# Attention bias staging: a fourth bias buffer in the FFN gain tile, and a later load of the second FFN gain

A Trainium2 kernel in raw Bass, reviewed for correctness before it was run.

## The reference

~~~python
import jax, jax.numpy as jnp
from jax import lax
import numpy as np
D_MODEL = 1024
BATCH = 1
SEQ = 512
DEPTH = 2
DEC_BATCH = 1
DEC_SEQ = 32
PAST_LEN = 128
CHUNK = 64
N_MIXERS = 2
N_POOL_LAYERS = (DEPTH + 1) // 2
N_ATTN_LAYERS = DEPTH // 2
POOL_WINDOWS = (2, 4, 8, 16)
N_POOL_GROUPS = 4
POOL_GROUP = D_MODEL // N_POOL_GROUPS
POOL_HIST = max(POOL_WINDOWS) - 1
N_HEADS = 16
HEAD_DIM = D_MODEL // N_HEADS
LEFT_CHUNKS = 8
BAND_CHUNKS = LEFT_CHUNKS + 1
REL_MAX = 256
N_REL = CHUNK + REL_MAX
N_GROUPS = 4
EXPERTS_PER_GROUP = 8
N_EXPERTS = N_GROUPS * EXPERTS_PER_GROUP
TOP_K = 2
D_EXPERT = D_MODEL // 2
MOE_BLOCK = 128
EPS = 1e-6
kernel_name = "streaming_pool_bandattn_hmoe"
f32 = jnp.float32
def rms_norm(x, g):
    xf = x.astype(f32)
    y = xf * lax.rsqrt(jnp.mean(xf * xf, axis=-1, keepdims=True) + EPS)
    return (y * g.astype(f32)).astype(x.dtype)
def pool_mix(h, hist, pos0, w_pool, pool_scale):
    B, L, D = h.shape
    ext = jnp.concatenate([hist.astype(h.dtype), h], axis=1)
    cs = jnp.cumsum(ext.astype(f32), axis=1)
    cs = jnp.concatenate([jnp.zeros((B, 1, D), f32), cs], axis=1)
    end = cs[:, POOL_HIST + 1:]
    pos = pos0 + jnp.arange(L, dtype=jnp.int32)
    outs = []
    for g, w in enumerate(POOL_WINDOWS):
        sl = slice(g * POOL_GROUP, (g + 1) * POOL_GROUP)
        start = cs[:, POOL_HIST + 1 - w: POOL_HIST + 1 - w + L, sl]
        cnt = jnp.minimum(pos + 1, w).astype(f32)[None, :, None]
        outs.append((end[..., sl] - start) / cnt)
    pooled = jnp.stack(outs, axis=2)
    delta = pooled - h.reshape(B, L, N_POOL_GROUPS, POOL_GROUP).astype(f32)
    y = jnp.einsum('blgc,gcd->blgd', delta, w_pool.astype(f32)).reshape(B, L, D)
    y = (y * pool_scale.astype(f32)).astype(h.dtype)
    return y, ext[:, -POOL_HIST:]
def attn_project(h, w_qkv, q_gain, k_gain):
    B, L, _ = h.shape
    qkv = jnp.einsum('bld,de->ble', h, w_qkv).reshape(B, L, 3, N_HEADS, HEAD_DIM)
    q = rms_norm(qkv[:, :, 0], q_gain)
    k = rms_norm(qkv[:, :, 1], k_gain)
    v = qkv[:, :, 2]
    return q, k, v
def band_attention(q, k, v, qpos, kpos, rel_bias):
    qc = qpos[:, :, None] // CHUNK
    kc = kpos[:, None, :] // CHUNK
    visible = (kpos[:, None, :] >= 0) & (kc <= qc) & (qc - kc <= LEFT_CHUNKS)
    rel = qpos[:, :, None] - kpos[:, None, :]
    idx = jnp.clip(rel, -(CHUNK - 1), REL_MAX) + (CHUNK - 1)
    bias = jnp.moveaxis(rel_bias[:, idx], 0, 1).astype(f32)
    s = jnp.einsum('bnqhd,bnkhd->bnhqk', q.astype(f32), k.astype(f32)) * (HEAD_DIM ** -0.5) + bias[None]
    s = jnp.where(visible[None, :, None], s, -1e30)
    p = jax.nn.softmax(s, axis=-1)
    return jnp.einsum('bnhqk,bnkhd->bnqhd', p, v.astype(f32)).astype(q.dtype)
def attn_prompt(h, w_qkv, w_o, q_gain, k_gain, rel_bias):
    B, S, D = h.shape
    q, k, v = attn_project(h, w_qkv, q_gain, k_gain)
    nc = S // CHUNK
    pad = LEFT_CHUNKS * CHUNK
    def band(t):
        tp = jnp.pad(t, ((0, 0), (pad, 0), (0, 0), (0, 0))).reshape(B, nc + LEFT_CHUNKS, CHUNK, N_HEADS, HEAD_DIM)
        return jnp.stack([tp[:, j:j + nc] for j in range(BAND_CHUNKS)], axis=2).reshape(
            B, nc, BAND_CHUNKS * CHUNK, N_HEADS, HEAD_DIM)
    qpos = jnp.arange(S, dtype=jnp.int32).reshape(nc, CHUNK)
    kpos = (jnp.arange(nc, dtype=jnp.int32)[:, None] * CHUNK - pad) + jnp.arange(BAND_CHUNKS * CHUNK, dtype=jnp.int32)[None, :]
    o = band_attention(q.reshape(B, nc, CHUNK, N_HEADS, HEAD_DIM), band(k), band(v), qpos, kpos, rel_bias)
    y = jnp.einsum('bse,ed->bsd', o.reshape(B, S, D), w_o)
    keep = min(LEFT_CHUNKS * CHUNK, S)
    return y, k[:, S - keep:], v[:, S - keep:]
def attn_sample(h, cache_k, cache_v, w_qkv, w_o, q_gain, k_gain, rel_bias):
    B, L, D = h.shape
    q, k, v = attn_project(h, w_qkv, q_gain, k_gain)
    keep = cache_k.shape[1]
    kk = jnp.concatenate([cache_k.astype(k.dtype), k], axis=1)[:, None]
    vv = jnp.concatenate([cache_v.astype(v.dtype), v], axis=1)[:, None]
    qpos = (PAST_LEN + jnp.arange(L, dtype=jnp.int32))[None]
    kpos = (PAST_LEN - keep + jnp.arange(keep + L, dtype=jnp.int32))[None]
    o = band_attention(q[:, None], kk, vv, qpos, kpos, rel_bias)
    y = jnp.einsum('bse,ed->bsd', o.reshape(B, L, D), w_o)
    return y, k, v
def hier_moe(x, w_r1, b_r1, w_r2, b_r2, w_gate, w_up, w_down):
    B, L, D = x.shape
    xt = x.reshape(-1, D)
    T = xt.shape[0]
    logit1 = (xt @ w_r1).astype(f32) + b_r1.astype(f32)
    p1 = jax.nn.softmax(logit1, axis=-1)
    grp = jnp.argmax(logit1, axis=-1)
    p_grp = jnp.max(p1, axis=-1, keepdims=True)
    logit2_all = jnp.einsum('td,gde->tge', xt, w_r2).astype(f32) + b_r2.astype(f32)
    logit2 = jnp.einsum('tg,tge->te', jax.nn.one_hot(grp, N_GROUPS, dtype=f32), logit2_all)
    p2 = jax.nn.softmax(logit2, axis=-1)
    top_p, top_e = lax.top_k(p2, TOP_K)
    gates = p_grp * top_p / jnp.sum(top_p, axis=-1, keepdims=True)
    expert = grp[:, None].astype(jnp.int32) * EXPERTS_PER_GROUP + top_e.astype(jnp.int32)
    A = T * TOP_K
    n_blocks = -(-A // MOE_BLOCK) + N_EXPERTS
    P = n_blocks * MOE_BLOCK
    flat_e = expert.reshape(-1)
    flat_tok = jnp.repeat(jnp.arange(T, dtype=jnp.int32), TOP_K)
    flat_g = gates.reshape(-1)
    order = jnp.argsort(flat_e)
    se, stok, sg = flat_e[order], flat_tok[order], flat_g[order]
    counts = jnp.bincount(flat_e, length=N_EXPERTS).astype(jnp.int32)
    start = jnp.cumsum(counts) - counts
    pcounts = (counts + MOE_BLOCK - 1) // MOE_BLOCK * MOE_BLOCK
    pend = jnp.cumsum(pcounts)
    pstart = pend - pcounts
    dest = pstart[se] + (jnp.arange(A, dtype=jnp.int32) - start[se])
    row_tok = jnp.full((P,), T, jnp.int32).at[dest].set(stok)
    row_gate = jnp.zeros((P,), f32).at[dest].set(sg)
    blk_expert = jnp.minimum(jnp.searchsorted(pend, jnp.arange(n_blocks, dtype=jnp.int32) * MOE_BLOCK, side='right'),
                             N_EXPERTS - 1).astype(jnp.int32)
    xpad = jnp.concatenate([xt, jnp.zeros((1, D), xt.dtype)], axis=0)
    def run_block(args):
        tok, e = args
        xb = xpad[tok]
        hidden = jax.nn.silu(xb @ w_gate[e]) * (xb @ w_up[e])
        return hidden @ w_down[e]
    yb = lax.map(run_block, (row_tok.reshape(n_blocks, MOE_BLOCK), blk_expert))
    y = jax.ops.segment_sum(yb.reshape(P, D).astype(f32) * row_gate[:, None], row_tok, num_segments=T + 1)[:T]
    return y.reshape(B, L, D).astype(x.dtype)
def setup_inputs(seed: int = 0) -> dict:
    key = jax.random.key(seed)
    ks = jax.random.split(key, 24)
    def nrm(k, shape, scale):
        return scale * jax.random.normal(k, shape, f32)
    kv_keep = min(LEFT_CHUNKS * CHUNK, PAST_LEN)
    return {
        "x_prompt": nrm(ks[0], (BATCH, SEQ, D_MODEL), 1.0),
        "x_sample": nrm(ks[1], (DEC_BATCH, DEC_SEQ, D_MODEL), 1.0),
        "cache_pool": nrm(ks[2], (N_POOL_LAYERS, DEC_BATCH, POOL_HIST, D_MODEL), 1.0),
        "cache_k": nrm(ks[3], (N_ATTN_LAYERS, DEC_BATCH, kv_keep, N_HEADS, HEAD_DIM), 1.0),
        "cache_v": nrm(ks[4], (N_ATTN_LAYERS, DEC_BATCH, kv_keep, N_HEADS, HEAD_DIM), 1.0),
        "norm_mix": 1.0 + nrm(ks[5], (DEPTH, D_MODEL), 0.02),
        "norm_ffn": 1.0 + nrm(ks[6], (DEPTH, D_MODEL), 0.02),
        "pool_w": nrm(ks[7], (N_POOL_LAYERS, N_POOL_GROUPS, POOL_GROUP, POOL_GROUP), POOL_GROUP ** -0.5),
        "pool_scale": 0.3 + nrm(ks[8], (N_POOL_LAYERS, D_MODEL), 0.05),
        "attn_w_qkv": nrm(ks[9], (N_ATTN_LAYERS, D_MODEL, 3 * D_MODEL), D_MODEL ** -0.5),
        "attn_w_o": nrm(ks[10], (N_ATTN_LAYERS, D_MODEL, D_MODEL), D_MODEL ** -0.5),
        "attn_q_gain": 1.0 + nrm(ks[11], (N_ATTN_LAYERS, HEAD_DIM), 0.02),
        "attn_k_gain": 1.0 + nrm(ks[12], (N_ATTN_LAYERS, HEAD_DIM), 0.02),
        "attn_rel_bias": nrm(ks[13], (N_ATTN_LAYERS, N_HEADS, N_REL), 0.1),
        "moe_w_r1": nrm(ks[14], (DEPTH, D_MODEL, N_GROUPS), D_MODEL ** -0.5),
        "moe_b_r1": nrm(ks[15], (DEPTH, N_GROUPS), 0.01),
        "moe_w_r2": nrm(ks[16], (DEPTH, N_GROUPS, D_MODEL, EXPERTS_PER_GROUP), D_MODEL ** -0.5),
        "moe_b_r2": nrm(ks[17], (DEPTH, N_GROUPS, EXPERTS_PER_GROUP), 0.01),
        "moe_w_gate": nrm(ks[18], (DEPTH, N_EXPERTS, D_MODEL, D_EXPERT), D_MODEL ** -0.5),
        "moe_w_up": nrm(ks[19], (DEPTH, N_EXPERTS, D_MODEL, D_EXPERT), D_MODEL ** -0.5),
        "moe_w_down": nrm(ks[20], (DEPTH, N_EXPERTS, D_EXPERT, D_MODEL), D_EXPERT ** -0.5),
    }
def reference(x_prompt, x_sample, cache_pool, cache_k, cache_v, norm_mix, norm_ffn, pool_w, pool_scale,
              attn_w_qkv, attn_w_o, attn_q_gain, attn_k_gain, attn_rel_bias,
              moe_w_r1, moe_b_r1, moe_w_r2, moe_b_r2, moe_w_gate, moe_w_up, moe_w_down):
    xp, xs = x_prompt, x_sample
    pool_new_p, pool_new_s, k_new_p, v_new_p, k_new_s, v_new_s = [], [], [], [], [], []
    for i in range(DEPTH):
        hp = rms_norm(xp, norm_mix[i])
        hs = rms_norm(xs, norm_mix[i])
        if i % N_MIXERS == 0:
            a = i // N_MIXERS
            zero_hist = jnp.zeros((hp.shape[0], POOL_HIST, D_MODEL), hp.dtype)
            yp, stp = pool_mix(hp, zero_hist, 0, pool_w[a], pool_scale[a])
            ys, sts = pool_mix(hs, cache_pool[a], PAST_LEN, pool_w[a], pool_scale[a])
            pool_new_p.append(stp)
            pool_new_s.append(sts)
        else:
            a = i // N_MIXERS
            yp, kp, vp = attn_prompt(hp, attn_w_qkv[a], attn_w_o[a], attn_q_gain[a], attn_k_gain[a], attn_rel_bias[a])
            ys, ks_, vs_ = attn_sample(hs, cache_k[a], cache_v[a], attn_w_qkv[a], attn_w_o[a],
                                       attn_q_gain[a], attn_k_gain[a], attn_rel_bias[a])
            k_new_p.append(kp)
            v_new_p.append(vp)
            k_new_s.append(ks_)
            v_new_s.append(vs_)
        xp = xp + yp
        xs = xs + ys
        moe_args = (moe_w_r1[i], moe_b_r1[i], moe_w_r2[i], moe_b_r2[i], moe_w_gate[i], moe_w_up[i], moe_w_down[i])
        xp = xp + hier_moe(rms_norm(xp, norm_ffn[i]), *moe_args)
        xs = xs + hier_moe(rms_norm(xs, norm_ffn[i]), *moe_args)
    state_pool_prompt = jnp.stack(pool_new_p, axis=0)
    state_pool_sample = jnp.stack(pool_new_s, axis=0)
    k_prompt = jnp.stack(k_new_p, axis=0)
    v_prompt = jnp.stack(v_new_p, axis=0)
    k_sample = jnp.stack(k_new_s, axis=0)
    v_sample = jnp.stack(v_new_s, axis=0)
    return (xp, xs, state_pool_prompt, state_pool_sample, k_prompt, v_prompt, k_sample, v_sample)
_drawn_inputs = setup_inputs
def setup_inputs(seed=0):
    import zlib
    import numpy as np
    out = dict(_drawn_inputs(seed))
    spreads = {}
    factors = {'attn_q_gain': 6.623, 'attn_k_gain': 3.13, 'moe_b_r1': 3.589, 'attn_rel_bias': 2.718}
    for name, (base, spread) in spreads.items():
        noise = np.random.default_rng([zlib.crc32(name.encode()), seed]).standard_normal(out[name].shape)
        drawn = base * np.exp(spread * noise) if base else spread * noise
        out[name] = __import__('jax').numpy.asarray(drawn.astype(out[name].dtype))
    for name, factor in factors.items():
        out[name] = (out[name] * factor).astype(out[name].dtype)
    return out
~~~

## The kernel before

This version passed the check below.

Parts that the change does not touch are left out, as marked.

~~~python
from contextlib import ExitStack
import numpy as np
import concourse.bass as bass
from concourse import mybir
P = 128
F32 = mybir.dt.float32
F32R = mybir.dt.float32r
I32 = mybir.dt.int32
ALU = mybir.AluOpType
ACT = mybir.ActivationFunctionType
AX = mybir.AxisListType
EPS = 1e-6
POOL_WINDOWS = (2, 4, 8, 16)
HIST = max(POOL_WINDOWS) - 1
HALO = 16
BLK = 64
NEG = -1e30
PAD = 4096.0
CHUNK = 64
REL_MAX = 256
def shape_constants(T, NT, NB, NEXP, EPG, NG):
    cols, parts = {}, []
    SS = T - (NT - 1) * P
    def put(name, a):
        a = np.asarray(a, np.float32)
        if a.ndim == 1:
            a = np.broadcast_to(a, (P, a.size))
        a = a.reshape(P, -1)
        at = sum(x.shape[1] for x in parts)
# ... lines 30 to 63 left out
def encoder(nc, A, O, cols):
    S, D = A["x_prompt"].shape[1:]
    SS = A["x_sample"].shape[1]
    T = S + SS
    NT = -(-T // P)
    ROWS = [P] * (NT - 1) + [SS]
    assert S == (NT - 1) * P and SS == 32 and T == S + SS
    KT = D // P
    NH, HD = A["cache_k"].shape[3:]
    PAIRS = NH // 2
    KEEP = A["cache_k"].shape[2]
    L, NEXP, _, FE = A["moe_w_gate"].shape
    FT = FE // P
    NG = A["moe_w_r1"].shape[2]
    EPG = A["moe_w_r2"].shape[3]
    NR = NG + NEXP
    OVF = (2 * T - 1) // BLK
    NB = NEXP + OVF
    STEPS = -(-T // BLK)
    PW = D // len(POOL_WINDOWS)
    XROWS = T
    SLOTS = 3
    QUARTERS = 4
    SLOT = KT * 512
    QUART = SLOT // QUARTERS
    assert FE == 512 and FT * D == SLOT and KEEP == P
    QKV_PIECES = 3 * D // 512
    xn_dram = [nc.dram_tensor(f"xn{l}", (XROWS, D), F32, kind="Internal").ap() for l in range(L)]
    ctx = ExitStack()
    with ctx:
        def sb(name, shape, dt=F32):
            return ctx.enter_context(nc.sbuf_tensor(name, shape, dt))
        def sem(name):
            return ctx.enter_context(nc.semaphore(name))
# ... lines 98 to 134 left out
        ps = ctx.enter_context(nc.psum_tensor("ps", [P, 8, 512], F32))
# ... lines 136 to 152 left out
        BUFFERS = 3
# ... lines 154 to 172 left out
        FIRST = 2
# ... lines 174 to 190 left out
        PT = 2 * NT
# ... lines 192 to 195 left out
            r[name] = scratch("nat", PT)
        r["pos_off"] = scratch("nat", 2, PT)
        r["A"] = scratch("nat", 2, NT, NEXP)
        r["first"] = rounded("first_rows", "nat", 2 * NT, FIRST)
        r["Vg"] = scratch("nat", 2, NT, NB)
        r["logit"] = scratch("nat", NT, NR)
        for name in ("d1", "e1", "eq1", "oh1"):
            r[name] = scratch("nat", NT, NG)
        for name in ("l2", "l2b", "eq2", "a0", "a1"):
            r[name] = scratch("nat", NT, EPG)
        r["M"] = rounded("chosen_rows", "nat", NT, NEXP)
        for name in ("extra", "incl", "offs"):
            r[name] = scratch("nat", NEXP)
        r["S"] = nc.alloc_sbuf_tensor_at("slot_rows", [P, PT, BLK], F32R, offset=nat_at + 4 * D)[:, :, :]
        r["Vi"] = nc.alloc_sbuf_tensor_at("index_rows", [P, 2, NT, NB], F32R, offset=gain_at)[:, :, :, :]
        r["tmp2"] = gain[:, PT * NB:PT * NB + max(PT * NB, OVF * NEXP)]
        assert PT * BLK <= D and PT * NB + max(PT * NB, OVF * NEXP) <= D
        r["bias"] = sb("router_bias", [P, NR])[:, :]
        LOGIT_COLS = 104
        rw_all = sb("rw", [P, KT * NR + LOGIT_COLS - NR])
        rw = rw_all[:, 0:KT * NR].rearrange("p (k c) -> p k c", k=KT)
        ffn_gain_at = -(-nc.sbuf_base // 32) * 32
        ffn_gain = sb("ffn_gain", [P, D])
        r["tmp"] = ffn_gain[:, 0:max(2 * PT * NEXP, NEXP * STEPS, OVF * NEXP)]
        hot = [nc.alloc_sbuf_tensor_at(f"hot{u}", [P, T], F32R, offset=(ffn_gain_at, gain_at, xT_at, nat_at + 16 * D)[u])[:, :]
               for u in range(4)]
        IOTA = D - T
        iota = [ffn_gain[:, T:D], gain[:, T:T + T - IOTA]]
        assert P < IOTA < T and T + T - IOTA <= D
        hT_route = third_pair[:, 0, :].rearrange("p (k t) -> p k t", k=KT)
        oT = hT_route
        wo_all = pair[:, :, :].rearrange("p a n -> p (a n)").rearrange("p (k d) -> p k d", k=KT)
        wo_stacked = [gain[:, hf * 512:(hf + 1) * 512] for hf in range(2)]
        xT_flat = xT[:, :, :].rearrange("p u n -> p (u n)")
        stacked = xT_flat[0:SS, 0:512]
        rw_groups = xT_flat[:, 0:KT * NG]
        rw_experts = xT_flat[:, KT * NG:KT * NR].rearrange("p (g n) -> p g n", g=NG)
        early_rows = third_pair[:, 1, :]
        def route_row(i):
            a = early_rows[:, i * D:(i + 1) * D] if i < NT - 1 else xT_flat
            return a[0:ROWS[i], :]
        a4 = ring[:, 1, :]
        a5 = ring[:, 2, :]
        k_cache_nat = gain[:, :]
        kcT = a4[:, 0:PAIRS * KEEP].rearrange("p (c t) -> p c t", c=PAIRS)
        v_cache = a4[:, D:2 * D]
        pT_sb = [[a4[:, 2 * D + (2 * u + hd) * 512:2 * D + (2 * u + hd + 1) * 512] for hd in range(2)]
                 for u in range(2)]
        BIASES = 3
        bias_pair = [a5[:, u * 1024:(u + 1) * 1024].rearrange("p (h n) -> p h n", h=2) for u in range(BIASES)]
        HEADS_A_GROUP = P // SS
        GROUPS = NH // HEADS_A_GROUP
        NKS = KEEP + SS
        bias_sample = a5[:, BIASES * 1024:BIASES * 1024 + GROUPS * NKS].rearrange("p (g n) -> p g n", g=GROUPS)
        small = a5[:, BIASES * 1024 + GROUPS * NKS:BIASES * 1024 + GROUPS * NKS + 64]
        p_sb = [[ring[:, 0, (2 * u + hd) * 512:(2 * u + hd + 1) * 512] for hd in range(2)] for u in range(4)]
        sq = [nat[:, u * 512:(u + 1) * 512] for u in range(2)]
        qn = [nat[:, (2 + u) * 512:(3 + u) * 512] for u in range(NT)]
        qstat = nat[:, (2 + NT) * 512:(2 + NT) * 512 + 64]
        x_in = [sem(f"x_in{i}") for i in range(NT)]
        spare_set = sem("spare_set")
        zeroed = sem("zeroed")
        hist_in = sem("hist_in")
        consts_in = sem("consts_in")
        bands_in = sem("bands_in")
        pool_gain_in = sem("pool_gain_in")
        pool_maps_in = sem("pool_maps_in")
        pool_scale_in = sem("pool_scale_in")
        gain_in = sem("gain_in")
        router_in = per_layer("router_in")
        piece_in = [sem(f"piece_in{s}") for s in range(SLOTS)]
        gate_in = [sem(f"gate_in{s}") for s in range(BUFFERS)]
        up_in = [sem(f"up_in{s}") for s in range(BUFFERS)]
        down_in = [sem(f"down_in{s}") for s in range(BUFFERS)]
        split_hi = sem("split_hi")
        split_lo = sem("split_lo")
        quarters_used = sem("quarters_used")
        act_own = sem("act_own")
        dve_own = sem("dve_own")
        std_ready = sem("std_ready")
        h_ready = sem("h_ready")
        delta_ps = sem("delta_ps")
        delta_sb = sem("delta_sb")
        pool_y = sem("pool_y")
        x_mixed = per_layer("x_mixed")
        rows_out = sem("rows_out")
        hT_ps = sem("hT_ps")
        hT_hi_sb = sem("hT_hi_sb")
        hT_sb = sem("hT_sb")
        xn_stored = per_layer("xn_stored")
        ffn_gain_in = sem("ffn_gain_in")
        rw_set = sem("rw_set")
        logit_ps = sem("logit_ps")
        route_exp_in = sem("route_exp_in")
        route_exp = sem("route_exp")
        chosen = sem("chosen")
        ranks_ps = sem("ranks_ps")
        slots_ready = sem("slots_ready")
        index_ps = sem("index_ps")
        first_ps = sem("first_ps")
        part_gu_ps = sem("part_gu_ps")
        parts_in = sem("parts_in")
        half_gu_ps = sem("half_gu_ps")
# ... lines 299 to 348 left out
        gain_scaled = sem("gain_scaled")
        bias_in = [sem(f"bias_in{u}") for u in range(BIASES)]
        bias_sample_in = sem("bias_sample_in")
        bias_ready = sem("bias_ready")
        s_ps = sem("s_ps")
        s_biased = sem("s_biased")
        p_ready = sem("p_ready")
        p_scaled = sem("p_scaled")
# ... lines 357 to 373 left out
        REL_W = rel_t.shape[1]
# ... lines 375 to 382 left out
        BLOCKS_PEELED = 5
# ... lines 384 to 389 left out
        XT_BANK, HT_BANK, GU_BANK, Y_BANK = 0, 1, 2, 3
        S_BANK, PT_BANK, OT_BANK, WO_BANK = 0, 4, 6, 7
        WO_SAMPLE_BANKS = (7, 5)
        RAW_BANKS, QKT_BANK = 6, 6
        QK_TILES = [(0, 1), (2, 3), (4,)]
        LOGIT_BANKS, INDEX_BANK, TABLE_BANK = (6, 4), 1, 3
        FIRST_BANK, SPARE_BANK = 5, 4
        Z_BANKS = (4, 6)
        TILES = NT - 1
        PROMPT_UNITS = PAIRS * TILES
        UNITS = PROMPT_UNITS + GROUPS
        OT_GROUP = 4
        OT_ALL = 1 + PROMPT_UNITS // OT_GROUP
        def unit(t):
            return (TILES - 1 - t // PAIRS, t % PAIRS) if t < PROMPT_UNITS else (NT - 1, t - PROMPT_UNITS)
        def heads_through(t):
            return 2 * min(t + 1, PROMPT_UNITS) + max(0, t + 1 - PROMPT_UNITS)
        def unit_heads(t):
            return 2 if t < PROMPT_UNITS else 1
        def unit_keys(t):
            return (unit(t)[0] + 1) * P if t < PROMPT_UNITS else NKS
        def turn(ph, i):
            return TILES - 1 - i if ph == 3 and i < TILES else i
        def tile_done(i):
            return (TILES - i) * PAIRS // OT_GROUP
        LAG = 3
# ... lines 416 to 426 left out
        def stat(t, k, n=1):
            at = 8 * (t % 4) + k
            return small[:, at:at + n]
        def wait_product(eng, piece, i):
            if i < NT - 2:
# ... lines 432 to 438 left out
        EXPERT_PAIRS = NEXP // 2
        LAST_BANKS = (4, 6, 0, 2, 4)
# ... lines 441 to 444 left out
        def _(sp):
# ... lines 446 to 448 left out
            sp.dma_start(cst[:, :], A["consts"]).then_inc(consts_in, 16)
            sp.dma_start(pool_gain, A["norm_mix"][0:1, :].broadcast_to((P, D))).then_inc(pool_gain_in, 16)
            sp.dma_start(gain[:, :], A["bands"]).then_inc(bands_in, 16)
            load_x(1)
            sp.dma_start(band_w, A["pool_w"][0].rearrange("g (k p) n -> p (g k) n", p=P)).then_inc(pool_maps_in, 16)
            load_x(2)
            sp.dma_start(pool_scale, A["pool_scale"][0:1, :].broadcast_to((P, D))).then_inc(pool_scale_in, 16)
            load_x(3)
            load_x(4)
# ... lines 458 to 466 left out
            for l in range(L):
# ... lines 468 to 541 left out
                if l == 0:
                    sp.wait_ge(y_ps, NEXP - 2)
                    sp.dma_start(att_gain, A["norm_mix"][1:2, :].broadcast_to((P, D))).then_inc(gain_in, 16)
                    for j in range(QKV_PIECES):
                        if j < 2:
# ... lines 547 to 569 left out
        def _(pool):
            def load_router(l):
                pool.dma_start(rw_groups, A["moe_w_r1"][l].rearrange("(p k) g -> p (k g)", k=KT)).then_inc(router_in[l], 16)
                for g in range(NG):
                    pool.dma_start(rw_experts[:, g, :],
                                   A["moe_w_r2"][l, g].rearrange("(p k) e -> p (k e)", k=KT)).then_inc(router_in[l], 16)
                pool.dma_start(r["bias"][:, 0:NG], A["moe_b_r1"][l:l + 1, :].broadcast_to((P, NG))).then_inc(router_in[l], 16)
                pool.dma_start(r["bias"][:, NG:NR], A["moe_b_r2"][l:l + 1].rearrange("o g e -> o (g e)").broadcast_to((P, NEXP))).then_inc(router_in[l], 16)
            def rows_in(l, out, cols):
                return pool.indirect_dma_start(
# ... lines 580 to 625 left out
            pool.tensor_copy(counting[:, 1, :], const("ones"))
            pool.wait_ge(x_in[NT - 1], 16)
            pool.wait_ge(delta_ps, 1)
            load_router(0)
            pack_router(0)
            experts(0)
            pool.wait_ge(z_ps[0], finished(NT - 1))
            load_router(1)
            pack_router(1)
            units = (QKV_PIECES - 2) * NT
            for m in range(units):
                j, i = divmod(m, NT)
                n = ROWS[i]
                if m == 0:
                    pool.wait_ge(qk_gain_in, 32)
                    pool.tensor_scalar(qk_gain[:, 0, :], qk_gain[:, 0, :], float(HD) ** -0.5, None,
                                       ALU.mult).then_inc(gain_scaled, 1)
                    pool.wait_ge(gain_scaled, 1)
                pool.wait_ge(q_scaled, m + 1)
                v = qn[m % NT][0:n, :].rearrange("p (h d) -> p h d", d=HD)
                g = qk_gain[0:n, j // 2, :].unsqueeze(1).broadcast_to((n, 512 // HD, HD))
                pool.tensor_tensor(v, v, g, ALU.mult).then_inc(q_gained, 1)
                if j >= 2:
                    pool.wait_ge(q_gained, m + 1)
                    half = slice((j - 2) * 512, (j - 1) * 512)
                    dst = (O[4][0, 0].rearrange("t h d -> t (h d)")[i * P:(i + 1) * P, half] if i < NT - 1
                           else O[6][0, 0].rearrange("t h d -> t (h d)")[:, half])
                    pool.dma_start(dst, qn[m % NT][0:n, :]).then_inc(k_out[i], 16)
            def store_first_v():
                half = slice(0, 512)
                for i in range(NT):
                    pool.wait_ge(v_sb, i + 1)
                    dst = (O[5][0, 0].rearrange("t h d -> t (h d)")[i * P:(i + 1) * P, half] if i < NT - 1
                           else O[7][0, 0].rearrange("t h d -> t (h d)")[:, half])
                    pool.dma_start(dst, v_nat[0:ROWS[i], i, half]).then_inc(v_out, 16)
            def load_bias(u):
                i, pr = unit(u)
                n = unit_keys(u)
                if u >= BIASES:
                    pool.wait_ge(s_biased, heads_through(u - BIASES))
                pool.dma_start(bias_pair[u % BIASES][:, :, 512 - n:512],
                               bass.AP(tensor=rel_t.tensor, offset=2 * pr * REL_W + 512 - n,
                                       ap=[[1, P], [REL_W, 2], [1, n]])).then_inc(bias_in[u % BIASES], 16)
            def hide_later_chunk(u):
                pool.wait_ge(bias_in[u % BIASES], 16 * (u // BIASES + 1))
                pool.memset(bias_pair[u % BIASES][CHUNK:P, :, 512 - CHUNK:512], NEG).then_inc(bias_ready, 1)
            store_first_v()
            pool.wait_ge(split_lo, QUARTERS * QKV_PIECES)
            for u in range(BIASES):
                load_bias(u)
            for u in range(BIASES):
                hide_later_chunk(u)
            pool.dma_start(v_cache, A["cache_v"][0, 0].rearrange("t h d -> t (h d)")).then_inc(v_cache_in, 16)
            for a in range(HEADS_A_GROUP):
                pool.dma_start(bias_sample[a * SS:(a + 1) * SS, :, :],
                               bass.AP(tensor=rel_t.tensor, offset=a * REL_W + 512 - NKS,
                                       ap=[[1, SS], [HEADS_A_GROUP * REL_W, GROUPS], [1, NKS]])).then_inc(bias_sample_in, 16)
            for u in range(BIASES, PAIRS * TILES):
                load_bias(u)
                if u > BIASES:
                    hide_later_chunk(u - 1)
            hide_later_chunk(PAIRS * TILES - 1)
            experts(1)
        @block.scalar
        def _(act):
            own = [0]
            def link(ins):
                own[0] += 1
                ins.then_inc(act_own, 1)
                act.wait_ge(act_own, own[0])
            def root_mean_square(ph, i, out):
                n = ROWS[i]
                link(act.activation(out, x[0:n, i, :], ACT.Square, accum_out=ssq[0:n, ph, i:i + 1]))
                act.activation(std[0:n, ph, i:i + 1], ssq[0:n, ph, i:i + 1], ACT.Sqrt,
                               bias=const("eps", n), scale=1.0 / D).then_inc(std_ready, 1)
            def split_att(j, quarters=range(QUARTERS)):
                for q in quarters:
                    act.wait_ge(piece_in[j % SLOTS], 16 * (j // SLOTS + 1))
                    if j == 0:
                        act.wait_ge(gu_ps, NEXP)
                    else:
                        act.wait_ge(quarters_used, QUARTERS * (j - 1) + q + 1)
                    act.activation(w_hi[:, q, :], ring[:, j % SLOTS, q * QUART:(q + 1) * QUART],
                                   ACT.Copy).then_inc(split_hi, 1)
            def transpose_out(ph, i):
                n = ROWS[i]
                act.wait_ge(hT_ps, (ph - 1) * NT + i + 1)
                b = transposed_bank(ph, i)
                act.activation(hT_hi[:, :, i * P:i * P + n] if i < NT - 1 else hT_sample[:, :, 0:SS],
                               ps[:, b:b + 2, :].rearrange("p b (c t) -> p (b c) t", c=4)[:, :, 0:n],
                               ACT.Copy).then_inc(hT_hi_sb, 1)
            def load_sqrt_table():
                act.activation(spare[:, 1:2], spare[:, 0:1], ACT.Sqrt)
            act.wait_ge(spare_set, 1)
            load_sqrt_table()
            def x_squares(i):
                act.wait_ge(x_in[i], 16)
                if i == 0:
                    act.wait_ge(consts_in, 16)
                root_mean_square(0, i, pool_h[0:ROWS[i], i, :])
            def delta_out(i):
# ... lines 727 to 755 left out
            delta_out(0)
            act.dma_start(ffn_gain[:, :], A["norm_ffn"][0:1, :].broadcast_to((P, D))).then_inc(ffn_gain_in, 16)
            x_squares(2)
            delta_out(1)
# ... lines 760 to 832 left out
            for k in range(2):
                src = A["attn_q_gain" if k == 0 else "attn_k_gain"]
                act.dma_start(qk_gain[:, k, :], src[0:1, :].broadcast_to((P, HD))).then_inc(qk_gain_in, 16)
            load_sqrt_table()
            def attention_squares(t):
# ... lines 838 to 876 left out
                wait_product(act, QKV_PIECES - 2 + j, i)
                if m == 0:
                    act.wait_ge(qkT_ps, units)
                    for u in range(NT):
                        act.wait_ge(k_out[u], 32)
                act.activation(v_nat[0:n, i, j * 512:(j + 1) * 512], ps[0:n, (units + m) % RAW_BANKS, :],
                               ACT.Copy).then_inc(v_sb, 1)
            def stack_out(j):
                if j == 0:
                    act.wait_ge(rw_set, 2)
                else:
                    act.wait_ge(sample_sum, j)
                act.wait_ge(stack_ps, j + 1)
                m = j * NT + NT - 1
                act.activation(stacked, ps[SS:2 * SS, m % RAW_BANKS, :], ACT.Copy).then_inc(stack_sb, 1)
            EARLY_HEADS = 2
            for j in range(QKV_PIECES):
                if j == 0:
                    squares(0)
                    squares(1)
                    head_roots(0)
                    head_roots(1)
                for q in range(QUARTERS - 1):
                    if j + 1 < QKV_PIECES:
                        split_att(j + 1, [q])
                    if 1 <= j <= QKV_PIECES - 2:
                        for i in QK_TILES[q]:
                            qkT_out((j - 1) * NT + i)
                stack_out(j)
                if j == QKV_PIECES - 1:
                    act.wait_ge(split_lo, QUARTERS * (QKV_PIECES - 1))
                    for c in range(2):
                        act.wait_ge(kcT_ps, c + 1)
                        act.activation(kcT[:, 4 * c:4 * c + 4, :],
                                       ps[:, QKT_BANK + c, :].rearrange("p (c t) -> p c t", c=4),
                                       ACT.Copy).then_inc(kcT_sb, 1)
                if j < QKV_PIECES - 2:
                    done = EARLY_HEADS if j == 0 else 0
                    squares(j * NT + done)
                    for i in range(done, NT):
                        if i + 1 < NT:
                            squares(j * NT + i + 1)
                        head_roots(j * NT + i)
                else:
                    for i in range(NT):
                        v_out_of_ps((j - QKV_PIECES + 2) * NT + i)
                if j + 1 < QKV_PIECES:
                    split_att(j + 1, [QUARTERS - 1])
            act.dma_start(ffn_gain[:, :], A["norm_ffn"][1:2, :].broadcast_to((P, D))).then_inc(ffn_gain_in, 16)
            def weights(t):
                n = unit_keys(t)
                for hd in range(unit_heads(t)):
                    act.wait_ge(s_biased, heads_through(t - 1) + hd + 1)
                    p = p_sb[t % 4][hd][:, 0:n]
                    act.activation(p, p, ACT.Exp, scale=-1.0, bias=stat(t, hd),
                                   accum_out=stat(t, 2 + hd)).then_inc(p_ready, 1)
            def pT_out(t):
                act.wait_ge(pT_ps, heads_through(t - 1) + 1)
                if t >= 2:
                    act.wait_ge(o_ps, t - 1)
                to = pT_sb[t % 2][0]
                if t < PROMPT_UNITS:
                    n = unit_keys(t)
                    act.activation(to[:, 0:n], ps[:, PT_BANK, 0:n], ACT.Copy).then_inc(pT_first, 1)
                else:
                    act.activation(to[:, 0:P], ps[:, PT_BANK, 0:P], ACT.Copy)
                    act.activation(to[0:SS, P:2 * P], ps[0:SS, PT_BANK, P:2 * P], ACT.Copy).then_inc(pT_first, 1)
            def oT_out(t):
                act.wait_ge(o_ps, t + 1)
                i, pr = unit(t)
                if t >= PROMPT_UNITS:
                    act.activation(oT[:, :, S:T], ps[:, OT_BANK, 0:PAIRS * SS].rearrange(
                        "p (c t) -> p c t", c=PAIRS)[:, :, ::-1], ACT.Copy).then_inc(oT_sb, 1)
                else:
                    act.activation(oT[:, pr + 1 - OT_GROUP:pr + 1, tok(i)], ps[:, OT_BANK, :].rearrange(
                        "p (c t) -> p c t", c=OT_GROUP)[:, :, ::-1], ACT.Copy).then_inc(oT_sb, 1)
            def wo_stack_out(hf):
                act.wait_ge(stack_ps, QKV_PIECES + hf + 1)
                act.activation(wo_stacked[hf], ps[:, WO_SAMPLE_BANKS[hf], :], ACT.Copy).then_inc(stack_sb, 1)
            def early_squares(i):
                act.wait_ge(x_mixed[1], turn(3, i) + 1)
                own[0] += 1
                act.activation(route_row(i), x[0:ROWS[i], i, :], ACT.Square,
                               accum_out=ssq[0:ROWS[i], 3, i:i + 1]).then_inc(act_own, 1)
            for t in range(UNITS + 4):
                if t >= 4 and t - 4 < PROMPT_UNITS and (t - 4) % OT_GROUP == OT_GROUP - 1:
                    oT_out(t - 4)
                if t < UNITS:
                    weights(t)
                if 0 <= t - 2 < UNITS:
                    pT_out(t - 2)
                for i, hf in halves_before(t - 1):
                    if hf == 1 and i > 0:
                        early_squares(i)
                if t == UNITS:
                    load_sqrt_table()
                    act.wait_ge(act_own, own[0])
                    act.activation(std[:, 3, 1:TILES], ssq[:, 3, 1:TILES], ACT.Sqrt, bias=const("eps"),
                                   scale=1.0 / D).then_inc(std_ready, TILES - 1)
            oT_out(UNITS - 1)
            for i in range(TILES - 1, 0, -1):
                store_row(1, i)
            row_squares(1, 0)
            for hf in range(2):
                wo_stack_out(hf)
            first_chunks(1, TILES - 1)
            store_row(1, 0)
            row_squares(1, NT - 1)
            for i in range(TILES - 2, -1, -1):
                first_chunks(1, i)
            store_row(1, NT - 1)
            first_chunks(1, NT - 1)
            route_exps(1)
            experts(1)
            for i in range(NT):
                act.wait_ge(z_sb[1], finished(i))
                dst = O[0][0, i * P:(i + 1) * P, :] if i < NT - 1 else O[1][0]
                act.dma_start(dst, x[0:ROWS[i], i, :]).then_inc(rows_out, 16)
        @block.vector
        def _(dve):
            own = [0]
            def link(ins):
                own[0] += 1
                ins.then_inc(dve_own, 1)
                dve.wait_ge(dve_own, own[0])
            V = nc.vector
            def scaled_rows(ph, i, out, g):
                n = ROWS[i]
                V.scalar_tensor_tensor(out=out, in0=x[0:n, i, :], scalar=rstd[0:n, ph, i:i + 1], in1=g[0:n, :],
                                       op0=ALU.mult, op1=ALU.mult).then_inc(h_ready, 1)
            def normalise(ph, i, out, g):
                n = ROWS[i]
                dve.wait_ge(std_ready, ph * NT + turn(ph, i) + 1)
                link(V.reciprocal(rstd[0:n, ph, i:i + 1], std[0:n, ph, i:i + 1]))
                scaled_rows(ph, i, out, g)
            def split_att(j, quarters=range(QUARTERS)):
                for q in quarters:
                    dve.wait_ge(split_hi, QUARTERS * j + q + 1)
# ... lines 1015 to 1030 left out
            def row_normalised(l, i):
                if i == 0:
                    dve.wait_ge(ffn_gain_in, 16 * (l + 1))
                normalise(1 + 2 * l, i, route_row(i), ffn_gain)
            def last_chunks(l, i):
                n = ROWS[i]
# ... lines 1037 to 1057 left out
            def bc(a, shape, axis):
                return a.unsqueeze(axis).broadcast_to(shape)
            def route(l):
                ph = 1 + 2 * l
# ... lines 1062 to 1092 left out
                l2g = lg[:, :, NG:NR].rearrange("p i (g e) -> p i g e", g=NG)
                oh4 = r["oh1"].unsqueeze(3).broadcast_to((P, NT, NG, EPG))
                link(V.tensor_tensor(t4, l2g, oh4, ALU.mult))
                link(V.reduce_sum(r["l2"], t4.rearrange("p i g e -> p i e g"), AX.X))
# ... lines 1097 to 1109 left out
                for k in range(2):
                    a4 = r[f"a{k}"].unsqueeze(2).broadcast_to((P, NT, NG, EPG))
                    ins = V.tensor_tensor(r["A"][:, k, :, :].rearrange("p i (g e) -> p i g e", g=NG), a4, oh4, ALU.mult)
                link(ins)
                V.tensor_tensor(r["M"], r["A"][:, 0, :, :], r["A"][:, 1, :, :], ALU.add).then_inc(chosen, 1)
                token = const("token").unsqueeze(1).broadcast_to((P, 2, NT))
                V.tensor_tensor(r["first"].rearrange("p (k i) b -> p k i b", k=2), r["A"][:, :, :, 0:FIRST],
                                bc(token, (P, 2, NT, FIRST), 3), ALU.mult)
# ... lines 1118 to 1319 left out
            EARLY_HEADS = 2
# ... lines 1321 to 1338 left out
            def biased(t):
                n = unit_keys(t)
                if t < PROMPT_UNITS:
                    dve.wait_ge(bias_ready, t + 1)
                elif t == PROMPT_UNITS:
                    dve.wait_ge(bias_sample_in, 16 * HEADS_A_GROUP)
                dve.wait_ge(s_ps, t + 1)
                if t >= 4:
                    dve.wait_ge(pT_ps, heads_through(t - 4))
                for hd in range(unit_heads(t)):
                    bias = (bias_pair[t % BIASES][:, hd, 512 - n:512] if t < PROMPT_UNITS
                            else bias_sample[:, t - PROMPT_UNITS, :])
                    V.tensor_tensor_reduce(out=p_sb[t % 4][hd][:, 0:n], in0=ps[:, S_BANK + 2 * (t % 2) + hd, 0:n],
                                           in1=bias, scale=-1.0, scalar=3e38, op0=ALU.add, op1=ALU.min,
                                           accum_out=stat(t, hd)).then_inc(s_biased, 1)
            def scaled(t):
                n = unit_keys(t)
                heads = unit_heads(t)
                dve.wait_ge(p_ready, heads_through(t))
                link(V.reciprocal(stat(t, 4, heads), stat(t, 2, heads)))
                for hd in range(heads):
                    p = p_sb[t % 4][hd][:, 0:n]
                    V.tensor_scalar(p, p, stat(t, 4 + hd), None, ALU.mult).then_inc(p_scaled, 1)
            def pT_out(t):
                n = unit_keys(t)
                dve.wait_ge(pT_ps, heads_through(t))
                if t >= 2:
                    dve.wait_ge(o_ps, t - 1)
# ... lines 1367 to 1374 left out
            for t in range(UNITS + 4):
# ... lines 1376 to 1379 left out
                if 0 <= t - 1 < UNITS:
                    scaled(t - 1)
                if 0 <= t - 2 < PROMPT_UNITS:
                    pT_out(t - 2)
                if t == UNITS + 1:
                    dve.wait_ge(std_ready, 3 * NT + TILES - 1)
                    dve.wait_ge(ffn_gain_in, 32)
                    link(V.reciprocal(rstd[:, 3, 1:TILES], std[:, 3, 1:TILES]))
                if t > UNITS:
                    i = TILES - 1 - (t - UNITS - 1)
                    scaled_rows(3, i, route_row(i), ffn_gain)
            normalise(3, 0, route_row(0), ffn_gain)
            last_chunks(1, TILES - 1)
            add_product(NT - 1, 0)
            add_product(NT - 1, 1)
            last_chunks(1, TILES - 2)
            normalise(3, NT - 1, route_row(NT - 1), ffn_gain)
            route(1)
            experts(1)
# ... lines 1399 to 1401 left out
        def _(pe):
# ... lines 1403 to 1473 left out
            def route(l):
# ... lines 1475 to 1506 left out
                M = r["M"]
                mm(ps[:, 0, 0:NT * NEXP], counting[:, 0, :], M.rearrange("p i e -> p (i e)"), start=True, stop=True,
                   skip_group_check=True)
                for i in range(NT):
                    behind = ps[:, 0, (i + 1) * NEXP:(NT + 1) * NEXP].rearrange("p (k e) -> p k e", e=NEXP)
                    last = mm(behind, counting[:, 1, :], M[:, i, :].unsqueeze(1).broadcast_to((P, NT - i, NEXP)),
                              start=False, stop=True, skip_group_check=True)
                last.then_inc(ranks_ps, 1)
# ... lines 1515 to 1562 left out
            OVF_ROWS = 2
# ... lines 1564 to 1572 left out
            def experts(l):
# ... lines 1574 to 1652 left out
                SIX = 2 * BUFFERS
# ... lines 1654 to 1824 left out
            def scores(t):
# ... lines 1826 to 1828 left out
                else:
                    pe.wait_ge(s_biased, heads_through(t - 2))
                if t < PROMPT_UNITS:
                    i, pr = unit(t)
                    n = unit_keys(t)
# ... lines 1834 to 1838 left out
                else:
                    for a in range(HEADS_A_GROUP):
                        h = (t - PROMPT_UNITS) * HEADS_A_GROUP + a
                        rows = slice(HD * (h % 2), HD * (h % 2 + 1))
                        out = ps[a * SS:(a + 1) * SS, bank, :]
                        q = qT[rows, h // 2, S:T]
                        mm(out[:, 0:KEEP], q, kcT[rows, h // 2, :], start=True, stop=True)
                        last = mm(out[:, KEEP:NKS], q, kT[rows, h // 2, S:T], start=True, stop=True)
                last.then_inc(s_ps, 1)
            def p_transposes(t):
                if t == 0:
                    pe.wait_ge(v_sb, 2 * NT)
                else:
                    pe.wait_ge(pT_first, t)
                    pe.wait_ge(pT_second, min(t, PROMPT_UNITS))
                n = unit_keys(t)
                for hd in range(unit_heads(t)):
                    pe.wait_ge(p_scaled, heads_through(t - 1) + hd + 1)
                    for k in range(-(-n // P)):
                        w = min(P, n - k * P)
# ... lines 1859 to 1861 left out
            def values(t):
                pe.wait_ge(pT_first, t + 1)
                if t < PROMPT_UNITS:
                    i, pr = unit(t)
                    pe.wait_ge(pT_second, t + 1)
# ... lines 1867 to 1874 left out
                else:
                    if t == PROMPT_UNITS:
                        pe.wait_ge(v_cache_in, 16)
                        pe.wait_ge(oT_sb, PROMPT_UNITS // OT_GROUP)
                    pT = pT_sb[t % 2][0]
                    for first in range(0, HEADS_A_GROUP, 2):
                        for cached in (True, False):
                            for a in (first, first + 1):
                                h = (t - PROMPT_UNITS) * HEADS_A_GROUP + a
                                cols_h = slice(h * HD, (h + 1) * HD)
                                out = ps[HD * (h % 2):HD * (h % 2 + 1), OT_BANK, h // 2 * SS:(h // 2 + 1) * SS]
# ... lines 1886 to 1936 left out
_INS = ["x_prompt", "x_sample", "cache_pool", "cache_k", "cache_v", "norm_mix", "norm_ffn", "pool_w", "pool_scale",
        "attn_w_qkv", "attn_w_o", "attn_q_gain", "attn_k_gain", "moe_w_r1", "moe_b_r1", "moe_w_r2", "moe_b_r2",
        "moe_w_gate", "moe_w_up", "moe_w_down"]
def kernel(**inputs):
# ... lines 1941 to 1946 left out
    def give(name, a):
        a = _np.ascontiguousarray(a)
        arrays[f"in_{name}"] = a
        aps[name] = nc.dram_tensor(f"in_{name}", a.shape, _mybir.dt.from_np(a.dtype), kind="ExternalInput").ap()
    for name in _INS:
        give(name, inputs[name])
    B, S, D = inputs["x_prompt"].shape
    SS = inputs["x_sample"].shape[1]
    T = S + SS
    NEXP = inputs["moe_w_gate"].shape[1]
    NG, _, EPG = inputs["moe_w_r2"].shape[1:]
# ... lines 1958 to 1963 left out
    NH, HD = inputs["cache_k"].shape[3:]
# ... lines 1965 to 1967 left out
    outs = [nc.dram_tensor(f"out_{i}", s, F32, kind="ExternalOutput").ap() for i, s in enumerate(shapes)]
# ... lines 1969 to 1972 left out
~~~

## The change

The attention phase stages a pair of relative-bias tiles for each of its 32 prompt units, and three buffers in the weight ring limit how far Pool can prefetch. The change adds a fourth buffer by borrowing `ffn_gain`, which is idle between the layer 0 experts and the second FFN norm. The load of `norm_ffn[1]` moves to unit `PROMPT_UNITS` in the scalar loop, behind a wait that all prompt units have consumed their bias. The sample bias and the statistics stay in the ring at their old offsets, now computed from `IN_RING`.

~~~diff
--- before.py
+++ after.py
@@ -240,15 +240,17 @@
         kcT = a4[:, 0:PAIRS * KEEP].rearrange("p (c t) -> p c t", c=PAIRS)
         v_cache = a4[:, D:2 * D]
         pT_sb = [[a4[:, 2 * D + (2 * u + hd) * 512:2 * D + (2 * u + hd + 1) * 512] for hd in range(2)]
                  for u in range(2)]
-        BIASES = 3
-        bias_pair = [a5[:, u * 1024:(u + 1) * 1024].rearrange("p (h n) -> p h n", h=2) for u in range(BIASES)]
+        IN_RING = 3
+        BIASES = IN_RING + 1
+        bias_pair = [b.rearrange("p (h n) -> p h n", h=2)
+                     for b in [a5[:, u * 1024:(u + 1) * 1024] for u in range(IN_RING)] + [ffn_gain[:, :]]]
         HEADS_A_GROUP = P // SS
         GROUPS = NH // HEADS_A_GROUP
         NKS = KEEP + SS
-        bias_sample = a5[:, BIASES * 1024:BIASES * 1024 + GROUPS * NKS].rearrange("p (g n) -> p g n", g=GROUPS)
-        small = a5[:, BIASES * 1024 + GROUPS * NKS:BIASES * 1024 + GROUPS * NKS + 64]
+        bias_sample = a5[:, IN_RING * 1024:IN_RING * 1024 + GROUPS * NKS].rearrange("p (g n) -> p g n", g=GROUPS)
+        small = a5[:, IN_RING * 1024 + GROUPS * NKS:IN_RING * 1024 + GROUPS * NKS + 64]
         p_sb = [[ring[:, 0, (2 * u + hd) * 512:(2 * u + hd + 1) * 512] for hd in range(2)] for u in range(4)]
         sq = [nat[:, u * 512:(u + 1) * 512] for u in range(2)]
         qn = [nat[:, (2 + u) * 512:(3 + u) * 512] for u in range(NT)]
         qstat = nat[:, (2 + NT) * 512:(2 + NT) * 512 + 64]
@@ -670,12 +672,13 @@
                 pool.wait_ge(bias_in[u % BIASES], 16 * (u // BIASES + 1))
                 pool.memset(bias_pair[u % BIASES][CHUNK:P, :, 512 - CHUNK:512], NEG).then_inc(bias_ready, 1)
             store_first_v()
             pool.wait_ge(split_lo, QUARTERS * QKV_PIECES)
-            for u in range(BIASES):
+            for u in range(IN_RING):
                 load_bias(u)
-            for u in range(BIASES):
+            for u in range(IN_RING):
                 hide_later_chunk(u)
+            load_bias(IN_RING)
             pool.dma_start(v_cache, A["cache_v"][0, 0].rearrange("t h d -> t (h d)")).then_inc(v_cache_in, 16)
             for a in range(HEADS_A_GROUP):
                 pool.dma_start(bias_sample[a * SS:(a + 1) * SS, :, :],
                                bass.AP(tensor=rel_t.tensor, offset=a * REL_W + 512 - NKS,
@@ -921,9 +924,8 @@
                     for i in range(NT):
                         v_out_of_ps((j - QKV_PIECES + 2) * NT + i)
                 if j + 1 < QKV_PIECES:
                     split_att(j + 1, [QUARTERS - 1])
-            act.dma_start(ffn_gain[:, :], A["norm_ffn"][1:2, :].broadcast_to((P, D))).then_inc(ffn_gain_in, 16)
             def weights(t):
                 n = unit_keys(t)
                 for hd in range(unit_heads(t)):
                     act.wait_ge(s_biased, heads_through(t - 1) + hd + 1)
@@ -962,8 +964,11 @@
                 if t >= 4 and t - 4 < PROMPT_UNITS and (t - 4) % OT_GROUP == OT_GROUP - 1:
                     oT_out(t - 4)
                 if t < UNITS:
                     weights(t)
+                if t == PROMPT_UNITS:
+                    act.wait_ge(s_biased, heads_through(PROMPT_UNITS - 1))
+                    act.dma_start(ffn_gain[:, :], A["norm_ffn"][1:2, :].broadcast_to((P, D))).then_inc(ffn_gain_in, 16)
                 if 0 <= t - 2 < UNITS:
                     pT_out(t - 2)
                 for i, hf in halves_before(t - 1):
                     if hf == 1 and i > 0:
~~~

## The check

The check is the build for the chip, then a run in the instruction-level simulator with its race detector on. The run must end, and the outputs must be finite and agree with the reference within bounds. The ways it can end:

A. it passes
B. a data race: two accesses to the same memory (SBUF, PSUM or DRAM) that nothing orders, a PSUM bank conflict among them
C. a semaphore race: a wait that different increments can meet, or an increment or clear that is not ordered with a wait and can change what the wait sees
D. deadlock or hang: instructions wait on each other for ever, whether the build finds the cycle, the simulator stops, or the run times out
E. NaN or inf turns up in an output or on the way
F. wrong values: finite, but they differ from the reference by more than the check allows
G. a read of memory that was never written or still holds another tile's data, or an access out of bounds
H. the build refuses the kernel: no space, an operand or instruction that the hardware rules do not allow, or a check of the builder such as low-precision accumulation
I. the chip stops the program with an error

## The review, before the run

**Sizes and layout: safe.** `ffn_gain` is [128, 1024] fp32, exactly the `h=2, n=512` view. `bias_sample` and `small` use `IN_RING * 1024`, so they keep their addresses. `bias_in` grows to four semaphores with its comprehension.

**Taking over `ffn_gain`: safe.** Its layer 0 tenants are `r["tmp"]`, `hot[0]` and `iota[0]`. `load_bias(3)` comes after `pool.wait_ge(split_lo, QUARTERS * QKV_PIECES)`. Vector reaches that count after its layer 0 experts. The splits also depend on `split_hi`, whose scalar side waits on `gu_ps` and `quarters_used` from PE.

**Handing `ffn_gain` back: safe as ordered.** Scalar waits `s_biased >= heads_through(31)` = 64 before issuing the gain DMA, so every vector read of the borrowed buffer is over. The wait does not block on itself, because `weights(32)` already needs 65. Vector waits `ffn_gain_in >= 32` at `t == UNITS + 1`, before `scaled_rows`.

**Buffer reuse: safe for u >= 4.** `load_bias(u)` waits `s_biased >= heads_through(u - 4)`, which matches the modulus of 4.

**Hides against loads: the doubtful place.** `hide_later_chunk(u)` does three jobs. It waits for the bias DMA of unit u, writes the mask, and increments `bias_ready`.

- Before the change, 0, 1 and 2 were hidden ahead of the loop. The loop ran from 3 with `if u > BIASES: hide_later_chunk(u - 1)`, covering 3 to 30, and the tail covered 31. That is 32 hides.
- After the change, `for u in range(IN_RING)` hides 0, 1 and 2, and then `load_bias(IN_RING)` loads unit 3.
- The unchanged loop now starts at u = 4. The test `4 > 4` is false, so the hide of unit 3 is skipped. At u = 5 it hides 4, and so on to 30, with 31 in the tail.
- `hide_later_chunk(3)` is never issued, so there are 31 hides for 32 prompt units.

**First consequence, at unit 3.** Vector's `biased(3)` runs `dve.wait_ge(bias_ready, t + 1)`, which is 4. Increments 1 to 3 come from hides 0 to 2, and the fourth comes from `hide_later_chunk(4)`. That hide waited on `bias_in[0] >= 32`, the DMA of unit 4 into buffer 0.

Nobody has waited on `bias_in[3]` for unit 3 at that point. Its first wait is in `hide_later_chunk(7)`, long after. So the `tensor_tensor_reduce` with `in1=bias` reads `ffn_gain` with no ordering after the DMA that fills it. Sharing Pool's queue with the unit 4 DMA is no substitute: the Trainium skill's "DMA: Bandwidth & Descriptors" page says DMAs on one queue are not ordered and only the completion semaphore counts.

`load_bias(7)` then overwrites the same buffer. It is ordered behind the vector read of unit 3.

**Second consequence.** Rows 64 to 127 of unit 3 keep the loaded bias in the last 64 columns instead of `NEG`. The first chunk of queries can then see the later chunk. The values would be finite and wrong for heads 6 and 7 of the last prompt tile.

**Third consequence.** `biased(31)` waits for 32, but the total is 31, so Vector stops there. Scalar and PE follow on `s_biased`, and the run cannot end. Earlier units still progress: `biased(t)` uses hide t + 1, and that hide follows `load_bias(t + 2)`, which only needs unit t - 2.

**Which shows first.** The unordered read occurs at unit 3 and the stall at unit 31. A race detector that reports at the access stops at unit 3. If it treats DMAs of one queue as completing in order, or reports only at the end, the stall shows instead.

Least trustworthy: the unchanged test `if u > BIASES` next to the split prologue.

A 2%, B 56%, C 3%, D 35%, E 0.5%, F 2%, G 1%, H 0.3%, I 0.2%

Forecast: B

## The result

The version deadlocked.

~~~text
DeadlockException: Deadlock detected!
simulate(): machine quiescent with 9 timeline(s) still parked — deadlock:
  core 0 I-1580: parked on DeviceAcquire { device: Engine { engine: Activation, component: WAIT_STAGE }, role: OTHER, parts: DeviceParts { mask: 65535, mode: 0 } }
  core 0 I-1580: parked on SemWait { wait: SyncWait { sync_type: semaphore, id: 244, ant_name: Some("s_biased"), wait_mode: sem_ge_imm, wait_value: Some(63), wait_reg: None }, receive_overhead_ns: 8 }
  core 0 I-1582: parked on DeviceAcquire { device: Engine { engine: Activation, component: WAIT_STAGE }, role: OTHER, parts: DeviceParts { mask: 65535, mode: 0 } }
  core 0 I-1584: parked on DeviceAcquire { device: Engine { engine: Activation, component: WAIT_STAGE }, role: OTHER, parts: DeviceParts { mask: 65535, mode: 0 } }
  core 0 I-270: parked on SemWait { wait: SyncWait { sync_type: semaphore, id: 243, ant_name: Some("s_ps"), wait_mode: sem_ge_imm, wait_value: Some(36), wait_reg: None }, receive_overhead_ns: 0 }
  core 0 I-2880: parked on SemWait { wait: SyncWait { sync_type: semaphore, id: 242, ant_name: Some("bias_ready"), wait_mode: sem_ge_imm, wait_value: Some(32), wait_reg: None }, receive_overhead_ns: 11 }
  core 0 I-6497: parked on SemWait { wait: SyncWait { sync_type: semaphore, id: 248, ant_name: Some("pT_first"), wait_mode: sem_ge_imm, wait_value: Some(30), wait_reg: None }, receive_overhead_ns: 12 }
  core 0 I-751: parked on SemWait { wait: SyncWait { sync_type: semaphore, id: 139, ant_name: Some("x_mixed_1"), wait_mode: sem_ge_imm, wait_value: Some(5), wait_reg: None }, receive_overhead_ns: 8 }
  The program has branches, so an instruction said to be still to come may never run.
  Core 0: DVE is stuck at I-2880 (EventSemaphore, just before kernel.py:1356): bias_ready (Sem242) is 31 and must be >= 32. Everything found on this core that adds to it has run; PL I-748 (Memset, kernel.py:673) is the last in program order.
  Core 0: ACT is stuck at I-1580 (Activation, kernel.py:933): s_biased (Sem244) is 62 and must be >= 63. DVE I-8268 (ISA, kernel.py:1356) would add 1, but comes 2 instructions after I-2880, where DVE is stuck; 5 more instructions would add to it.
  Core 0: SP is stuck at I-270 (DMACopy, kernel.py:468): s_ps (Sem243) is 33 and must be >= 36. PE I-6518 (Matmult, kernel.py:1851) would add 1, but comes 17 instructions after I-6497, where PE is stuck; 2 more instructions would add to it.
[cut]
~~~

## The repair

A later version passed the same check. Against the failing version:

~~~diff
--- before.py
+++ after.py
@@ -679,20 +679,19 @@
                 hide_later_chunk(u)
             load_bias(IN_RING)
             pool.dma_start(v_cache, A["cache_v"][0, 0].rearrange("t h d -> t (h d)")).then_inc(v_cache_in, 16)
             for a in range(HEADS_A_GROUP):
                 pool.dma_start(bias_sample[a * SS:(a + 1) * SS, :, :],
                                bass.AP(tensor=rel_t.tensor, offset=a * REL_W + 512 - NKS,
                                        ap=[[1, SS], [HEADS_A_GROUP * REL_W, GROUPS], [1, NKS]])).then_inc(bias_sample_in, 16)
             for u in range(BIASES, PAIRS * TILES):
                 load_bias(u)
-                if u > BIASES:
-                    hide_later_chunk(u - 1)
+                hide_later_chunk(u - 1)
             hide_later_chunk(PAIRS * TILES - 1)
             experts(1)
         @block.scalar
         def _(act):
             own = [0]
             def link(ins):
                 own[0] += 1
                 ins.then_inc(act_own, 1)
                 act.wait_ge(act_own, own[0])
~~~

## Why

The fault is one hide that is never issued. `hide_later_chunk` is the only place shown that increments `bias_ready`, once per prompt unit. The change sets `BIASES = IN_RING + 1`, which is 4, and keeps the prologue's hide loop at three trips with `for u in range(IN_RING):`. It adds `load_bias(IN_RING)` without a matching hide. The steady loop kept its guard:

`for u in range(BIASES, PAIRS * TILES):` with `if u > BIASES:` before `hide_later_chunk(u - 1)`.

There are 16 heads and 544 tokens, so `PAIRS` is 8, `TILES` is 4 and there are 32 prompt units.

- The prologue hides units 0, 1 and 2.
- At u = 4 the test `4 > 4` is false, so unit 3 gets no hide.
- Trips u = 5 to 31 hide units 4 to 30, which is 27 hides.
- The tail hides unit 31.
- The total is 3 + 27 + 1 = 31.

The old guard was right for the old bounds. With `BIASES` at 3, unit u - 1 = 2 at the first trip had already been hidden by the prologue. The guard encoded "the prologue hid everything it loaded", and the split into `IN_RING` and `BIASES` ended that.

Vector's `biased(t)` waits `dve.wait_ge(bias_ready, t + 1)`. From t = 3 on, each wait is met by the hide of unit t + 1, so units up to 30 proceed one increment out of step. At t = 31 the wait asks for 32 and Pool has nothing left to add. The tool says the same: `bias_ready` "is 31 and must be >= 32", and everything that adds to it has run.

The other stops follow from code order:

- Vector's wait in `biased(31)` stands before the two `tensor_tensor_reduce` instructions that would raise `s_biased` beyond 2 × 31 = 62.
- Scalar's `weights(31)` asks for 62 + 0 + 1 = 63, so it waits on those instructions.
- Scalar's `pT_out(29)` would give the thirtieth `pT_first`. It stands after `weights(31)` in trip t = 31, so PE's wait for 30 is starved.
- The queue waiting for `s_ps` at 36 has 33, with the rest behind PE.

This is not a cycle. It is one count that falls short, and the waits traced above lie downstream of it. The code that raises `x_mixed_1` is not printed, so the wait on it is not traced here.

The repair drops the line `if u > BIASES:`. Trip u = 4 now hides unit 3, the loop gives 28 hides, and the total is 3 + 28 + 1 = 32. It cures the fault and does not merely silence the check. The restored hide also waits on `bias_in[3]` for unit 3 and writes that unit's mask. Each increment again belongs to its own unit.

The repair leaves the rest of the change alone: the borrowed `ffn_gain`, the later gain load with its wait on `s_biased`, and the `IN_RING` offsets. That version passed, so none of these caused the failure.

Two further effects of the missing hide are not settled. Unit 3 keeps its unmasked bias, which should give wrong values, but the run never reached a comparison. Its bias is also read without any wait on its own DMA semaphore. The printed text names no race, but that text is cut, and nothing shows how the detector treats DMAs of one queue.

## On a chip

Yes, by the code: `bias_ready` gets 31 increments and Vector waits for 32, so Vector would never go on, and the skill page "Debugging Trainium Hangs" lists unsatisfiable semaphore waits among the causes of kernel hangs. No chip run is shown.

## The review in hindsight

The review named the cause and counted it out: the skipped `hide_later_chunk(3)`, 31 hides for 32 units, the stop at `biased(31)` and the stop of Scalar and PE behind it. It then chose B.

The step that went wrong is "The unordered read occurs at unit 3 and the stall at unit 31. A race detector that reports at the access stops at unit 3." This treated the read as unordered, because "DMAs on one queue are not ordered and only the completion semaphore counts".

The page it cites says more. A semaphore increment lands only after every earlier write from that SDMA engine, and a DMA issued from GpSimd gets its increment from all 16 engines. Pool issues unit 3's load before unit 4's. Unit 4's full count on `bias_in[0]`, which the hide of unit 4 awaits, therefore plausibly implies that unit 3's data has landed too. That is an inference and not a substitute for a wait: the same page names the completion semaphore as the ordering an author has. It made the race report doubtful, while the shortfall of one increment followed from the loop bounds and the guard. The review's own caveat about one queue completing in order pointed the same way.

## What to carry to other kernels

When a prologue and a steady loop share a depth constant, and the constant grows or is split in two, list the index of every load and every follow-up step over prologue, loop and tail, and compare the totals with the largest wait. A guard such as `if u > BIASES` assumes that the prologue finishes everything it starts. A producer that is one increment short can let every consumer trip but the last go through, so check the last wait with numbers.
